# A change to a kernel

A Trainium2 kernel in Tile. Each change is traced through the code before it is run; then its result is given, and at the end why.

## The inputs

From the reference program:

~~~python
D_MODEL = 1024
BATCH = 1
SEQ = 256
DEPTH = 2
HEAD_DIM = 64
DSA_HEADS = 4
IDX_HEADS = 4
IDX_DIM = 32
DSA_TOPK = 256
MOBA_HEADS = 4
MOBA_BLOCK = 256
MOBA_TOPK = 3
MOBA_Q_CHUNK = 32
MLA_HEADS = 4
MLA_Q_LORA = 384
MLA_KV_LORA = 256
MLA_NOPE = 64
MLA_ROPE = 32
MLA_V = 64
ROPE_THETA = 10000.0
DIL_PATTERNS = ((128, 1), (512, 4), (2048, 16))
DIL_GROUPS = 3
DIL_HEADS = 4
N_BRANCH = 4
BRANCH_WIDTH = 4 * HEAD_DIM
D_FF = 2816
REL_BUCKETS = 32
REL_MAX_DIST = 2048
N_BIAS_HEADS = DSA_HEADS + MOBA_HEADS + DIL_GROUPS * DIL_HEADS
Q_BLOCK = 128
RMS_EPS = 1e-6
IN_SPLITS = (
    DSA_HEADS * HEAD_DIM,
    HEAD_DIM,
    HEAD_DIM,
    IDX_HEADS * IDX_DIM,
    IDX_DIM,
    IDX_HEADS,
    3 * MOBA_HEADS * HEAD_DIM,
    MLA_Q_LORA,
    MLA_KV_LORA,
    MLA_ROPE,
    3 * DIL_GROUPS * DIL_HEADS * HEAD_DIM,
    N_BRANCH * D_MODEL,
)
IN_WIDTH = sum(IN_SPLITS)
IN_OFFSETS = tuple(int(o) for o in np.cumsum(IN_SPLITS)[:-1])
_drawn_inputs = setup_inputs
def setup_inputs(seed: int = 0) -> dict:
    key = jax.random.key(seed)
    ks = jax.random.split(key, 17)
    def nrm(k, shape, scale):
        return scale * jax.random.normal(k, shape, jnp.float32)
    def gain(k, shape):
        return 1.0 + 0.05 * jax.random.normal(k, shape, jnp.float32)
    return {
        'x': nrm(ks[0], (BATCH, SEQ, D_MODEL), 1.0),
        'norm_gain': gain(ks[1], (DEPTH, 3, D_MODEL)),
        'w_in': nrm(ks[2], (DEPTH, D_MODEL, IN_WIDTH), D_MODEL ** -0.5),
        'b_gate': nrm(ks[3], (DEPTH, N_BRANCH, D_MODEL), 0.02),
        'qk_gain_a': gain(ks[4], (DEPTH, 2, HEAD_DIM)),
        'qk_gain_b': gain(ks[5], (DEPTH, 2, HEAD_DIM)),
        'qk_gain_c': gain(ks[6], (DEPTH, 2, MLA_NOPE + MLA_ROPE)),
        'qk_gain_d': gain(ks[7], (DEPTH, 2, HEAD_DIM)),
        'mla_norm_q': gain(ks[8], (DEPTH, MLA_Q_LORA)),
        'w_mla_uq': nrm(ks[9], (DEPTH, MLA_Q_LORA, MLA_HEADS * (MLA_NOPE + MLA_ROPE)), MLA_Q_LORA ** -0.5),
        'mla_norm_kv': gain(ks[10], (DEPTH, MLA_KV_LORA)),
        'w_mla_ukv': nrm(ks[11], (DEPTH, MLA_KV_LORA, MLA_HEADS * (MLA_NOPE + MLA_V)), MLA_KV_LORA ** -0.5),
        'w_branch': nrm(ks[12], (DEPTH, N_BRANCH, BRANCH_WIDTH, D_MODEL), BRANCH_WIDTH ** -0.5),
        'w_out': nrm(ks[13], (DEPTH, D_MODEL, D_MODEL), D_MODEL ** -0.5),
        'rel_bias': nrm(ks[14], (N_BIAS_HEADS, REL_BUCKETS), 0.5),
        'w_ffn_in': nrm(ks[15], (DEPTH, 2, D_MODEL, 2 * D_FF), D_MODEL ** -0.5),
        'w_ffn_out': nrm(ks[16], (DEPTH, 2, D_FF, D_MODEL), D_FF ** -0.5),
    }
def setup_inputs(seed=0):
    import zlib
    import numpy as np
    out = dict(_drawn_inputs(seed))
    spreads = {}
    factors = {'b_gate': 8.0,
     'qk_gain_a': 4.371,
     'qk_gain_b': 4.525,
     'qk_gain_c': 4.498,
     'qk_gain_d': 4.639,
     'mla_norm_q': 6.624,
     'mla_norm_kv': 3.935}
    for name, (base, spread) in spreads.items():
        noise = np.random.default_rng([zlib.crc32(name.encode()), seed]).standard_normal(out[name].shape)
        drawn = base * np.exp(spread * noise) if base else spread * noise
        out[name] = jnp.asarray(drawn.astype(out[name].dtype))
    for name, factor in factors.items():
        out[name] = (out[name] * factor).astype(out[name].dtype)
    return out
~~~

## The kernel

This version passes the check below. Parts that the changes do not touch are left out, as marked.

~~~python
from contextlib import ExitStack, contextmanager
import numpy as np
import concourse.bass as bass
import concourse.tile as tile
from concourse import mybir
from concourse._compat import with_exitstack
F32 = mybir.dt.float32
F32R = mybir.dt.float32r
AF = mybir.ActivationFunctionType
ALU = mybir.AluOpType
AX = mybir.AxisListType
PSUM = bass.MemoryType.PSUM
D = 1024
T = 256
NT = 2
DEPTH = 2
KC = 8
DFF = 2816
NFF = DFF // 128
INW = 8388
G0 = 4292
EPS = 1e-6
NEG = -1e30
CUT = -3e38
ORD = (1, 2, 0, 3)
GONE = -3.4028234663852886e38
NLINE = 21
LLEN = 384
TOPK = 64
def constants():
# ... lines 31 to 51 left out
    rope = np.concatenate([np.cos(ang), np.sin(ang)], axis=1).astype(np.float32)
    return {
        "onehot": onehot,
        "dmask": mask,
# ... lines 56 to 59 left out
def tile_trunk(ctx: ExitStack, tc: tile.TileContext, a: dict, out: bass.AP):
    nc = tc.nc
    const = ctx.enter_context(tc.tile_pool(name="const", bufs=1))
    raw_p = ctx.enter_context(tc.tile_pool(name="raw", bufs=5))
    hi_p = ctx.enter_context(tc.tile_pool(name="hi", bufs=3))
    lo_p = ctx.enter_context(tc.tile_pool(name="lo", bufs=3))
    h_p = ctx.enter_context(tc.tile_pool(name="h", bufs=1))
    wk = ctx.enter_context(tc.tile_pool(name="wk", bufs=2))
    sm = ctx.enter_context(tc.tile_pool(name="sm", bufs=4))
    dr = ctx.enter_context(tc.tile_pool(name="dr", bufs=1, space=bass.MemoryType.DRAM))
    pa = ctx.enter_context(tc.tile_pool(name="pa", bufs=1, space=PSUM))
    pm = ctx.enter_context(tc.tile_pool(name="pm", bufs=2, space=PSUM))
    pt = ctx.enter_context(tc.tile_pool(name="pt", bufs=2, space=PSUM))
    def f(ap):
        return ap.bitcast(F32)
    x = const.tile([128, NT, D], F32, name="x")
    def load_x(i):
        nc.sync.dma_start(out=x[:, i, :], in_=a["x"][0, i * 128:(i + 1) * 128, :])
    load_x(0)
    ident = const.tile([128, 128], F32, name="ident")
    nc.gpsimd.dma_start(out=ident[:], in_=a["ident"])
    ones = const.tile([128, 128], F32, name="ones")
    nc.vector.memset(ones[:], 1.0)
    gn = const.tile([128, DEPTH * 3, KC], F32, name="gn")
    rows = wk.tile([DEPTH * 3 * KC, 128], F32, name="rows", tag="av")
    nc.scalar.dma_start(out=rows[:], in_=a["norm_gain"].rearrange("l n (c p) -> (l n c) p", p=128))
    gp = pt.tile([128, 512], F32, name="pt", tag="pt")
    nc.tensor.transpose(gp[:, :DEPTH * 3 * KC], rows[:], ident[:DEPTH * 3 * KC, :DEPTH * 3 * KC])
    nc.vector.tensor_copy(gn[:].rearrange("p n c -> p (n c)"), gp[:, :DEPTH * 3 * KC])
    neg_half = const.tile([128, 16], F32, name="neg_half")
    nc.vector.memset(neg_half[:], -0.5)
    def rsqrt_mean(ss, n, count, by=None):
        ms = sm.tile([128, 16], F32, name="ms", tag="ms")
        nc.vector.tensor_scalar(out=ms[:, :n], in0=ss[:, :n], scalar1=1.0 / count, scalar2=EPS,
                                op0=ALU.mult, op1=ALU.add)
        rs = sm.tile([128, 16], F32, name="rs", tag="rs")
        nc.gpsimd.tensor_tensor(rs[:, :n], ms[:, :n], neg_half[:, :n], op=ALU.pow)
        if by is not None:
            nc.vector.tensor_scalar(out=rs[:, :n], in0=rs[:, :n], scalar1=by, scalar2=None, op0=ALU.mult)
        return rs
    def norm(l, n):
        hh = h_p.tile([128, KC, T], F32R, name="hh", tag="hh")
        hl = h_p.tile([128, KC, T], F32R, name="hl", tag="hl")
        rs = sm.tile([128, 16], F32, name="rt", tag="rt", bufs=2)
        rb = wk.tile([128, T], F32, name="rb", tag="rb", bufs=1)
        def main(i):
            xg = []
            for q in range(2):
                ps = pt.tile([128, 4, 128], F32, name="pt", tag="pt")
                for c in range(4):
                    nc.tensor.transpose(ps[:, c, :], x[:, i, (4 * q + c) * 128:(4 * q + c + 1) * 128], ident[:])
                xg.append(wk.tile([128, 4, 128], F32, name="xg", tag="pT"))
                g = gn[:, 3 * l + n, 4 * q:4 * q + 4].rearrange("p (c o) -> p c o", o=1)
                nc.vector.tensor_tensor(xg[q][:], ps[:], g.to_broadcast([128, 4, 128]), op=ALU.mult)
                nc.scalar.copy(hh[:, 4 * q:4 * q + 4, i * 128:i * 128 + 128], xg[q][:])
            for q in range(2):
                o = (slice(None), slice(4 * q, 4 * q + 4), slice(i * 128, i * 128 + 128))
                nc.vector.tensor_tensor(hl[o], xg[q][:], f(hh[o]), op=ALU.subtract)
        def stats(i):
            ss = sm.tile([128, 16], F32, name="ss", tag="ss")
            for h in range(2):
                junk = wk.tile([128, 512], F32, name="junk", tag="e", bufs=3)
                nc.scalar.activation(out=junk[:], in_=x[:, i, h * 512:(h + 1) * 512], func=AF.Square,
                                     scale=D ** -0.5, accum_out=ss[:, h:h + 1])
            ms = sm.tile([128, 16], F32, name="ms", tag="ms")
            nc.vector.scalar_tensor_tensor(out=ms[:, 0:1], in0=ss[:, 0:1], scalar=EPS, in1=ss[:, 1:2],
                                           op0=ALU.add, op1=ALU.add)
            nc.gpsimd.tensor_tensor(rs[:, i:i + 1], ms[:, 0:1], neg_half[:, 0:1], op=ALU.pow)
        def rows():
            for i in range(NT):
                dg = wk.tile([128, 128], F32, name="dg", tag="av")
                nc.vector.tensor_scalar(out=dg[:], in0=ident[:], scalar1=rs[:, i:i + 1], scalar2=None, op0=ALU.mult)
                ps = pt.tile([128, 128], F32, name="pt", tag="pt")
                nc.tensor.matmul(ps[:], lhsT=ones[:], rhs=dg[:], start=True, stop=True)
                nc.scalar.copy(rb[:, i * 128:(i + 1) * 128], ps[:])
        return main, stats, (hh, hl, rs, rb, rows)
    def raw_tile(name="raw"):
        return raw_p.tile([128, 2048], F32, name=name, tag="raw")
    NB = {"br": 2, "xn": 2}
    own = [("whi", "wlo", i) for i in range(3)]
    late = own + [("dq", "dk")]
    ends = late + [("br", "br"), ("xn", "xn")]
    wide = own + [("cq", "ck"), ("dq", "dk"), ("dv", "bqk"), ("aqk", "br"), ("xn", "xn")]
    used = {}
    def split(src, slots=own, eng=None):
        k, m = src.shape[1], src.shape[2]
        key = min(slots, key=lambda k: used.get(k, 0))
        ht, lt = key[:2]
        used[key] = max(used.values(), default=0) + 1
        if ht == "whi":
            hi = hi_p.tile([128, 1024], F32R, name="whi", tag="whi")
            lo = lo_p.tile([128, 1024], F32R, name="wlo", tag="wlo")
        else:
            hi = wk.tile([128, 1024], F32R, name="whi", tag=ht, bufs=NB.get(ht, 1))
            lo = wk.tile([128, 1024], F32R, name="wlo", tag=lt, bufs=NB.get(lt, 1))
        hv = hi[:, :k * m].rearrange("p (k m) -> p k m", k=k)
        lv = lo[:, :k * m].rearrange("p (k m) -> p k m", k=k)
        nc.scalar.copy(hv, src)
        (eng or nc.vector).tensor_tensor(lv, src, f(hv), op=ALU.subtract)
        return hv, lv
    def mm3(ps, lh, ll, rh, rl, start, stop):
        nc.tensor.matmul(ps, lhsT=lh, rhs=rh, start=start, stop=False)
        nc.tensor.matmul(ps, lhsT=lh, rhs=rl, start=False, stop=False)
        nc.tensor.matmul(ps, lhsT=ll, rhs=rh, start=False, stop=stop)
    pinned = (mybir.EngineType.PE, mybir.EngineType.Activation, mybir.EngineType.DVE)
    @contextmanager
    def in_order():
        traced = nc.cur_bb.bb.instructions
        n = len(traced)
        yield
        last = {}
        for ins in traced[n:]:
            e = ins.engine
            if e not in pinned:
                continue
            if e in last:
                tc.add_manual_dep(ins, last[e].name,
                                  mybir.DependencyInfo(mybir.DependencyClass.NoSync, mybir.DependencyReason.DATA),
                                  reason="in_order")
            last[e] = ins
    def ffn(l, s, nxt=None, aside=None):
# ... lines 181 to 184 left out
        def pair_tile():
            p = wk.tile([128, 2, T], F32R, name="act", tag="tg", bufs=6)
            return p[:, 0], p[:, 1]
        def load_up(j):
            rv = []
            for g in range(2):
                rv.append(raw_tile()[:].rearrange("p (k n) -> p k n", k=KC))
                c0 = g * DFF + j * 256
                if early:
                    for q in range(2):
                        nc.sync.dma_start(out=rv[g][:, 4 * q:4 * q + 4], in_=wi[:, 4 * q:4 * q + 4, c0:c0 + 256])
                        if j == g == q == 0:
                            load_x(1)
                else:
                    nc.sync.dma_start(out=rv[g], in_=wi[:, :, c0:c0 + 256])
            return rv
        def first(j):
            rv, w = load_up(j), []
            slots = wide if j or not s else ends
            def one(g, q):
                w.append(split(rv[g][:, 4 * q:4 * q + 4, :], slots, nc.gpsimd if j == 0 and (l or s) else None))
            return w, [lambda g=g, q=q: one(g, q) for g in range(2) for q in range(2)]
        def up_first(j, w):
            for c in range(2):
                act[2 * j + c] = pair_tile()
            for i in range(NT):
                t = slice(i * 128, (i + 1) * 128)
                ps = pm.tile([128, 2, T], F32, name="pm", tag="pm")
                for g in range(2):
                    for k in range(KC):
                        wh, wl = w[2 * g + k // 4]
                        mm3(ps[:, g, :], hh[:, k, t], hl[:, k, t], wh[:, k % 4, :], wl[:, k % 4, :],
                            k == 0, k == KC - 1)
                    if i == 0:
                        yield
                sl = wk.tile([128, T], F32, name="sl", tag="sl")
                nc.scalar.activation(out=sl[:], in_=ps[:, 0, :], func=AF.Silu, scale=rs[:, i:i + 1])
                av = wk.tile([128, T], F32, name="av", tag="av")
                nc.vector.scalar_tensor_tensor(out=av[:], in0=ps[:, 1, :], scalar=rs[:, i:i + 1], in1=sl[:],
                                               op0=ALU.mult, op1=ALU.mult)
                if j == i == 0:
                    while todo:
                        todo.pop(0)()
                pst = pt.tile([128, 4, 128], F32, name="pt", tag="pt")
                for c in range(2):
                    nc.tensor.transpose(pst[:, c, :], av[:, c * 128:(c + 1) * 128], ident[:])
                for c in range(2):
                    ah, al = act[2 * j + c]
                    nc.scalar.copy(ah[:, t], pst[:, c, :])
                    nc.vector.tensor_tensor(al[:, t], pst[:, c, :], f(ah[:, t]), op=ALU.subtract)
        def up(j, rv):
            for c in range(2):
                ps = pm.tile([128, 2, T], F32, name="pm", tag="pm")
                for g in range(2):
                    wh, wl = split(rv[g][:, :, c * 128:(c + 1) * 128], wide)
                    for k in range(KC):
                        mm3(ps[:, g, :], wh[:, k, :], wl[:, k, :], hh[:, k, :], hl[:, k, :],
                            k == 0, k == KC - 1)
                z = wk.tile([128, 2, T], F32, name="z", tag="pT")
                nc.vector.tensor_tensor(z[:], ps[:], rb[:].rearrange("p (o t) -> p o t", o=1)
                                        .to_broadcast([128, 2, T]), op=ALU.mult)
                sl = wk.tile([128, T], F32, name="sl", tag="sl")
                nc.scalar.activation(out=sl[:], in_=z[:, 0, :], func=AF.Silu)
                av = wk.tile([128, T], F32, name="av", tag="av")
                nc.vector.tensor_tensor(av[:], z[:, 1, :], sl[:], op=ALU.mult)
                ah, al = pair_tile()
                nc.scalar.copy(ah, av[:])
                nc.gpsimd.tensor_tensor(al, av[:], f(ah), op=ALU.subtract)
                act[2 * j + c] = (ah, al)
        wcur = {}
        last = []
        def grow(i):
            for h in range(2):
                xs = x[:, i, h * 512:(h + 1) * 512]
                nc.vector.scalar_tensor_tensor(out=xs, in0=acc[2 * i + h][:], scalar=0.5, in1=xs,
                                               op0=ALU.mult, op1=ALU.add)
                if nxt is None:
                    nc.sync.dma_start(out=out[0, i * 128:(i + 1) * 128, h * 512:(h + 1) * 512], in_=xs)
        def down_w(m):
            if m % 2 == 0:
                wcur["raw"] = raw_tile()[:].rearrange("p (m n) -> p m n", m=2)
                nc.sync.dma_start(out=wcur["raw"], in_=wo[:, m:m + 2, :])
            return split(wcur["raw"][:, m % 2:m % 2 + 1, :], wide)
        def down(m, w, i):
            wh, wl = w
            ah, al = act[m]
            for h in range(2):
                t = slice(i * 128, (i + 1) * 128)
                n = slice(h * 512, (h + 1) * 512)
                mm3(acc[2 * i + h][:], ah[:, t], al[:, t], wh[:, 0, n], wl[:, 0, n], m == 0, m == NFF - 1)
        w0, todo = first(0)
        w1, more = first(1)
        todo += more
        hh, hl, rs, rb, rows = yield todo
        yield from up_first(0, w0)
        rows()
        acc = [pa.tile([128, 512], F32, name=f"acc{j}", tag=f"a{j}") for j in range(4)]
        for j in range(1, NFF // 2):
            if j < 2:
                for _ in up_first(j, w1):
                    pass
            else:
                up(j, load_up(j))
            if aside and j == 3:
                aside()
            for m in ((2 * j - 4, 2 * j - 3) if j > 1 else ()):
                w = down_w(m)
                for i in range(NT):
                    down(m, w, i)
        for m in range(NFF - 4, NFF):
            last.append((m, down_w(m)))
        join(lambda: [down(m, w, 0) for m, w in last], lambda: grow(0),
             [lambda m=m, w=w: down(m, w, 1) for m, w in last], lambda: grow(1), nxt, 4)
    def join(rows0, grow0, tail, grow1, nxt, early):
        if nxt is None:
# ... lines 300 to 303 left out
            grow1()
            return
        block, l, n = nxt
        todo = next(block)
        for _ in range(early):
            todo.pop(0)()
        with in_order():
            rows0()
            grow0()
            main, stats, h = norm(l, n)
            tail[0]()
            main(0)
            todo.pop(0)()
            for t in tail[1:]:
                t()
            grow1()
            block.send(h)
            main(1)
            todo.pop(0)()
            stats(0)
            next(block)
            stats(1)
    bias = const.tile([128, NLINE, T], F32, name="bias")
    gT = const.tile([128, 96], F32, name="gT")
    rope = const.tile([128, NT, 32], F32, name="rope")
    gc = const.tile([128, 2, DEPTH, 96], F32, name="gc")
    def setup():
        oh = wk.tile([32, LLEN], F32, name="oh", tag="xn")
        tc.keep_in_program_order(nc.scalar.dma_start(out=oh[:], in_=a["onehot"]))
        rb = wk.tile([32, 32], F32, name="rb", tag="sl")
        nc.vector.memset(rb[:], 0.0)
        tc.keep_in_program_order(nc.scalar.dma_start(out=rb[0:20, :], in_=a["rel_bias"]))
        dm = wk.tile([NLINE, LLEN], F32, name="dm", tag="e", bufs=3)
        tc.keep_in_program_order(nc.scalar.dma_start(out=dm[:], in_=a["dmask"]))
        ps = pt.tile([128, 512], F32, name="pt", tag="pt")
        nc.tensor.transpose(ps[:32, :32], rb[:], ident[:32, :32])
        rbt = wk.tile([32, 32], F32, name="rbt", tag="av")
        nc.vector.tensor_copy(rbt[:], ps[:32, :32])
        ps = pt.tile([128, 512], F32, name="pt", tag="pt")
        nc.tensor.matmul(ps[:NLINE, :LLEN], lhsT=rbt[:, :NLINE], rhs=oh[:], start=True, stop=True)
        line = wk.tile([NLINE, LLEN], F32, name="line", tag="e", bufs=3)
        nc.vector.tensor_tensor(line[:], ps[:NLINE, :LLEN], dm[:], op=ALU.add)
        ld = dr.tile([NLINE, LLEN], F32, name="ld")
        tc.keep_in_program_order(nc.sync.dma_start(out=ld[:], in_=line[:]))
        rep = dr.tile([NLINE, 128, LLEN], F32, name="rep")
        rv = rep[:]
        lv = ld[:]
        src = bass.AP(tensor=lv.tensor, offset=lv.offset, ap=[[LLEN, NLINE], [0, 128], [1, LLEN]])
        tc.keep_in_program_order(nc.sync.dma_start(out=rep[:], in_=src))
        src = bass.AP(tensor=rv.tensor, offset=rv.offset + 127, ap=[[LLEN - 1, 128], [128 * LLEN, NLINE], [1, T]])
        tc.keep_in_program_order(nc.sync.dma_start(out=bias[:], in_=src))
        def load(dst, src):
            tc.keep_in_program_order(nc.scalar.dma_start(out=dst, in_=src))
# ... lines 357 to 361 left out
        gr = wk.tile([96, 128], F32, name="gr", tag="sl")
# ... lines 363 to 369 left out
        ps = pt.tile([128, 512], F32, name="pt", tag="pt")
        nc.tensor.transpose(ps[:, :96], gr[:], ident[:96, :96])
        nc.vector.tensor_copy(gT[:], ps[:, :96])
        nc.vector.tensor_scalar(out=gT[:, 0:64], in0=gT[:, 0:64], scalar1=0.5, scalar2=None, op0=ALU.mult)
# ... lines 374 to 379 left out
    def head_rsqrt(v, nh, w, by=None):
        sq = wk.tile([128, 512], F32, name="sq", tag="e", bufs=3)
        sv = sq[:, :nh * w].rearrange("p (h c) -> p h c", c=w)
        nc.scalar.activation(out=sv, in_=v, func=AF.Square, scale=1.0 if by is None else by)
        ss = sm.tile([128, 16], F32, name="ss", tag="ss")
        nc.vector.tensor_reduce(out=ss[:, :nh], in_=sv, axis=AX.X, op=ALU.add)
        return rsqrt_mean(ss, nh, w, by)
    def bc(r, n, w):
        return r[:, :n].rearrange("p (h o) -> p h o", o=1).to_broadcast([128, n, w])
    def mixer(l, nxt):
        wi = a["w_in"][l].rearrange("(k p) n -> p k n", p=128)
        turn = [0]
        def gcol(j, qk):
            c = 64 + 4 * j + 2 * l + qk
            return gT[:, c:c + 1]
        def tiles():
            turn[0] += 2
            return [pa.tile([128, 512], F32, name="zp", tag=f"a{(turn[0] + i) % 4}") for i in range(NT)]
        def weights(c0, n, slots=own, pool=()):
            for q in range(2):
                rv = raw_tile()[:, :4 * n].rearrange("p (k n) -> p k n", k=4)
                nc.sync.dma_start(out=rv, in_=wi[:, 4 * q:4 * q + 4, c0:c0 + n])
                for e in range(2):
                    yield split(rv[:, 2 * e:2 * e + 2, :], slots, nc.gpsimd if 2 * q + e in pool else None)
        def part(ps, n, i, e, w):
            t = slice(i * 128, (i + 1) * 128)
            wh, wl = w
            for k in range(2):
                kk = 2 * e + k
                mm3(ps[:, :n], hh[:, kk, t], hl[:, kk, t], wh[:, k, :], wl[:, k, :], kk == 0, kk == KC - 1)
        def project(c0, n, use, pool=(), w=None):
            ps = tiles()
            for e, w in enumerate(w or weights(c0, n, own, pool)):
                for i in range(NT):
                    part(ps[i], n, i, e, w)
            for i in range(NT):
                use(i, ps[i])
        g0, g1 = weights(804, 512, wide, (0, 1, 2, 3)), weights(0, 384, wide)
        w0, w1 = [], []
        todo = [lambda: w0.append(next(g0))] * 4 + [lambda: w1.append(next(g1))] * 4
        hh, hl, rt, rb, rows = yield todo
        ps0 = tiles()
        for i in range(NT):
            for e in range(4):
                part(ps0[i], 512, i, e, w0[e])
                if i == 0 and e % 2:
                    yield
            if i == 0:
                while todo:
                    todo.pop(0)()
        rows()
        def transposed(dst, src, i, ncol, gain=None):
            done = 0
            while done < ncol:
                n = min(4, ncol - done)
                ps = pt.tile([128, 4, 128], F32, name="pt", tag="pt")
                for c in range(n):
                    nc.tensor.transpose(ps[:, c, :], src[:, (done + c) * 128:(done + c + 1) * 128], ident[:])
                o = dst[:, done:done + n, i * 128:(i + 1) * 128]
                if gain is None:
                    nc.scalar.copy(o, ps[:, :n])
                else:
                    nc.scalar.activation(out=o, in_=ps[:, :n], func=AF.Copy, scale=gain)
                done += n
        def heads(i, ps, c0, nh, dst, gain):
            v = ps[:, c0:c0 + nh * 64].rearrange("p (h c) -> p h c", c=64)
            rs = head_rsqrt(v, nh, 64, rt[:, i:i + 1])
            zn = wk.tile([128, 512], F32, name="zn", tag="pT")
            nc.vector.tensor_tensor(zn[:, :nh * 64].rearrange("p (h c) -> p h c", c=64), v, bc(rs, nh, 64),
                                    op=ALU.mult)
            transposed(dst, zn, i, nh // 2, gain)
        def values(i, ps, c0, nh, dst, h0=0):
            v = ps[:, c0:c0 + nh * 64].rearrange("p (h c) -> p h c", c=64)
            nc.vector.tensor_scalar(out=dst[:, i, h0:h0 + nh, 0:64], in0=v, scalar1=rt[:, i:i + 1], scalar2=None,
                                    op0=ALU.mult)
        def value_tile(name, nh):
            v = wk.tile([128, NT, nh, 65], F32, name=name, tag=name, bufs=1)
            nc.gpsimd.memset(v[:, :, :, 64:65], 1.0)
            return v
        def new(name, n, rows=128):
            return wk.tile([rows, n, T], F32, name=name, tag=name, bufs=1)
        brh, brl = {}, {}
        def softmax_pv(i, logits, pv, o, h):
            mx = sm.tile([128, 16], F32, name="mx", tag="mx")
            e = wk.tile([128, 768], F32, name="e", tag="e", bufs=3)
            off = 0
            for j, (ps, b) in enumerate(logits):
                n = int(np.prod(ps.shape[1:]))
                ev = e[:, off:off + n]
                if len(ps.shape) == 3:
                    ev = ev.rearrange("p (g s) -> p g s", g=ps.shape[1])
                nc.vector.tensor_tensor_reduce(out=ev, in0=ps, in1=b, scale=1.0, scalar=CUT, op0=ALU.add,
                                               op1=ALU.max, accum_out=mx[:, j:j + 1])
                off += n
            nm = sm.tile([128, 16], F32, name="nm", tag="nm")
# ... lines 475 to 477 left out
            p = e
            nc.scalar.activation(out=p[:, :off], in_=e[:, :off], func=AF.Exp, bias=nm[:, 0:1])
            nb = off // 128
            pT = wk.tile([128, 6, 128], F32, name="pT", tag="pT")
            done = 0
            while done < nb:
                n = min(4, nb - done)
                ps = pt.tile([128, 4, 128], F32, name="pt", tag="pt")
                for c in range(n):
                    nc.tensor.transpose(ps[:, c, :], p[:, (done + c) * 128:(done + c + 1) * 128], ident[:])
                if h % 2:
                    nc.scalar.copy(pT[:, done:done + n, :], ps[:, :n, :])
                else:
                    nc.vector.tensor_copy(pT[:, done:done + n, :], ps[:, :n, :])
                done += n
            for j in range(nb):
                nc.tensor.matmul(o[:, h, :], lhsT=pT[:, j, :], rhs=pv(j), start=j == 0, stop=j == nb - 1)
        def finish(n, i, o):
            rz = sm.tile([128, 16], F32, name="rz", tag="rz")
            nc.vector.reciprocal(out=rz[:, :4].rearrange("p (h o) -> p h o", o=1), in_=o[:, :, 64:65])
            y = wk.tile([128, 256], F32, name="bo", tag="sl")
            nc.vector.tensor_tensor(y[:].rearrange("p (h c) -> p h c", c=64), o[:, :, 0:64], bc(rz, 4, 64),
                                    op=ALU.mult)
            if n not in brh:
                br = wk.tile([128, 2, 2, T], F32R, name="br", tag="br")
                brh[n], brl[n] = br[:, 0], br[:, 1]
            ps = pt.tile([128, 4, 128], F32, name="pt", tag="pt")
            for c in range(2):
                nc.tensor.transpose(ps[:, c, :], y[:, c * 128:(c + 1) * 128], ident[:])
            s = (slice(None), slice(None), slice(i * 128, i * 128 + 128))
            nc.scalar.copy(brh[n][s], ps[:, :2, :])
            nc.vector.tensor_tensor(brl[n][s], ps[:, :2, :], f(brh[n][s]), op=ALU.subtract)
        def pair(t, h):
            return t[64 * (h % 2):64 * (h % 2) + 64, h // 2, :]
        aqk, bqk = new("aqk", 4), new("bqk", 4)
        aq, ak, iq = aqk[:, 0:2], aqk[:, 2:3], aqk[:, 3:4]
        bq, bk = bqk[:, 0:2], bqk[:, 2:4]
        av = value_tile("av_a", 1)
        ik = new("ik", 1)
        iw = wk.tile([128, NT, 4], F32, name="iw", tag="iw", bufs=1)
        bv = value_tile("bv", 4)
        def use_a(i, ps):
            v = ps[:, 0:320].rearrange("p (h c) -> p h c", c=64)
            rs = head_rsqrt(v, 5, 64, rt[:, i:i + 1])
            zn = wk.tile([128, 512], F32, name="zn", tag="pT")
            zv = zn[:].rearrange("p (h c) -> p h c", c=64)
            nc.vector.tensor_tensor(zv[:, 0:5], v, bc(rs, 5, 64), op=ALU.mult)
            nc.gpsimd.tensor_copy(zv[:, 5:6], zv[:, 4:5])
            transposed(aq, zn, i, 2, gcol(0, 0))
            transposed(ak, zn[:, 256:384], i, 1, gcol(0, 1))
            values(i, ps, 320, 1, av)
        def use_ib(i, ps):
            zi = wk.tile([128, 256], F32, name="zi", tag="e", bufs=3)
            r = rt[:, i:i + 1]
            nc.vector.tensor_scalar(out=zi[:, 0:128], in0=ps[:, 0:128], scalar1=r, scalar2=None, op0=ALU.mult)
            nc.vector.tensor_scalar(out=zi[:, 128:256].rearrange("p (r c) -> p r c", r=4),
                                    in0=ps[:, 128:160].rearrange("p (o c) -> p o c", o=1).to_broadcast([128, 4, 32]),
                                    scalar1=r, scalar2=None, op0=ALU.mult)
            nc.vector.tensor_scalar(out=iw[:, i, :], in0=ps[:, 160:164], scalar1=r, scalar2=0.5, op0=ALU.mult,
                                    op1=ALU.mult)
            transposed(iq, zi, i, 1)
            transposed(ik, zi[:, 128:256], i, 1)
            heads(i, ps, 164, 4, bq, gcol(1, 0))
        def use_b(i, ps):
            heads(i, ps, 0, 4, bk, gcol(1, 1))
            values(i, ps, 256, 4, bv)
# ... lines 544 to 548 left out
        def indexer():
            for i in range(NT):
                n = 128 * (i + 1)
                o = 256 - n
                sc = wk.tile([128, T], F32, name="sc", tag=f"sc{i}", bufs=1)
                for h in range(4):
                    hp = slice(32 * h, 32 * h + 32)
                    ps = pt.tile([128, 512], F32, name="pt", tag="pt")
                    nc.tensor.matmul(ps[:, :n], lhsT=iq[hp, 0, i * 128:(i + 1) * 128], rhs=ik[hp, 0, :n],
                                     start=True, stop=True, tile_position=(32 * h, 0))
                    rl = wk.tile([128, T], F32, name="rl", tag="sl")
                    nc.scalar.activation(out=rl[:, :n], in_=ps[:, :n], func=AF.Relu, scale=32.0 ** -0.5)
                    if h == 0:
                        nc.vector.tensor_scalar(out=sc[:, :n], in0=rl[:, :n], scalar1=iw[:, i, 0:1], scalar2=None,
                                                op0=ALU.mult)
                    else:
                        nc.vector.scalar_tensor_tensor(out=sc[:, :n], in0=rl[:, :n], scalar=iw[:, i, h:h + 1],
                                                       in1=sc[:, :n], op0=ALU.mult, op1=ALU.add)
                    yield
                nc.vector.tensor_tensor(sc[:, :n], sc[:, :n], bias[:, 20, o:], op=ALU.add)
                for _ in range(TOPK // 8):
                    m8 = sm.tile([128, 16], F32, name="m8", tag="m8")
                    nc.vector.max(out=m8[:, :8], in_=sc[:, :n])
                    nc.vector.match_replace(out=sc[:, :n], in_to_replace=m8[:, :8], in_values=sc[:, :n],
                                            imm_value=GONE)
                    yield
                nc.vector.tensor_scalar(out=sc[:, :n], in0=sc[:, :n], scalar1=GONE, scalar2=NEG,
                                        op0=ALU.not_equal, op1=ALU.mult)
                sel[i] = sc
                yield
        cqh, cql = (wk.tile([128, 3, T], F32R, name="cqs", tag="xn") for _ in range(2))
        cks = wk.tile([128, 2, 2, T], F32R, name="cks", tag="br")
        ckh, ckl = cks[:, 0], cks[:, 1]
        kr = wk.tile([128, NT, 32], F32, name="kr", tag="kr", bufs=1)
        def latent(i, ps, w, hi, lo, g0):
            sq = wk.tile([128, 512], F32, name="sq", tag="e", bufs=3)
            ss = sm.tile([128, 16], F32, name="ss", tag="ss")
            nc.scalar.activation(out=sq[:, :w], in_=ps[:, :w], func=AF.Square, scale=rt[:, i:i + 1],
                                 accum_out=ss[:, 0:1])
            rs = rsqrt_mean(ss, 1, w, rt[:, i:i + 1])
            zn = wk.tile([128, 512], F32, name="zn", tag="pT")
            nc.vector.tensor_scalar(out=zn[:, :w], in0=ps[:, :w], scalar1=rs[:, 0:1], scalar2=None, op0=ALU.mult)
            pst = pt.tile([128, 4, 128], F32, name="pt", tag="pt")
            for c in range(w // 128):
                nc.tensor.transpose(pst[:, c, :], zn[:, c * 128:(c + 1) * 128], ident[:])
            t = slice(i * 128, (i + 1) * 128)
            for c in range(w // 128):
                g = gT[:, g0 + c:g0 + c + 1]
                nc.scalar.activation(out=hi[:, c, t], in_=pst[:, c, :], func=AF.Copy, scale=g)
                nc.vector.scalar_tensor_tensor(out=lo[:, c, t], in0=pst[:, c, :], scalar=g, in1=f(hi[:, c, t]),
                                               op0=ALU.mult, op1=ALU.subtract)
        def use_cq(i, ps):
            latent(i, ps, 384, cqh, cql, 76 + 3 * l)
        def use_ckv(i, ps):
            latent(i, ps, 256, ckh, ckl, 82 + 2 * l)
            nc.vector.tensor_scalar(out=kr[:, i, :], in0=ps[:, 256:288], scalar1=rt[:, i:i + 1], scalar2=None,
                                    op0=ALU.mult)
        project(1316, 384, use_cq)
        project(1700, 288, use_ckv)
        cq = wk.tile([96, 4, T], F32, name="cq", tag="cq", bufs=1)
        ck = wk.tile([96, 4, T], F32, name="ck", tag="ck", bufs=1)
        cv = value_tile("cv", 4)
        def rope_heads(i, v, g, dst):
            rs = head_rsqrt(v, 4, 96)
            zn = wk.tile([128, 512], F32, name="zn", tag="pT")
            z = zn[:, :384].rearrange("p (h c) -> p h c", c=96)
            nc.vector.tensor_tensor(z, v, bc(rs, 4, 96), op=ALU.mult)
            gb = g.rearrange("p (o c) -> p o c", o=1).to_broadcast([128, 4, 96])
            nc.vector.tensor_tensor(z, z, gb, op=ALU.mult)
            cs = rope[:, i, 0:16].rearrange("p (o c) -> p o c", o=1).to_broadcast([128, 4, 16])
            sn = rope[:, i, 16:32].rearrange("p (o c) -> p o c", o=1).to_broadcast([128, 4, 16])
            ro = wk.tile([128, 4, 4, 16], F32, name="ro", tag="av")
            x1, x2 = z[:, :, 64:80], z[:, :, 80:96]
# ... lines 622 to 625 left out
            nc.vector.tensor_tensor(x1, ro[:, 0], ro[:, 1], op=ALU.subtract)
            nc.vector.tensor_tensor(x2, ro[:, 2], ro[:, 3], op=ALU.add)
            pst = pt.tile([128, 4, 128], F32, name="pt", tag="pt")
            for h in range(4):
                nc.tensor.transpose(pst[:96, h, :], z[:, h, :], ident[:])
            nc.scalar.copy(dst[:, :, i * 128:(i + 1) * 128], pst[:96])
        def lora():
# ... lines 633 to 640 left out
            for i in range(NT):
                t = slice(i * 128, (i + 1) * 128)
                ps = pm.tile([128, 512], F32, name="pm", tag="pm")
                for k in range(3):
                    mm3(ps[:, :384], cqh[:, k, t], cql[:, k, t], uqh[k], uql[k], k == 0, k == 2)
                qv = ps[:, :384].rearrange("p (h c) -> p h c", c=96)
                rope_heads(i, qv, gc[:, 0, l, :], cq)
                ps = pm.tile([128, 512], F32, name="pm", tag="pm")
                for k in range(2):
                    mm3(ps[:], ckh[:, k, t], ckl[:, k, t], ukh[:, k, :], ukl[:, k, :], k == 0, k == 1)
                pv = ps[:].rearrange("p (h c) -> p h c", c=128)
                kf = wk.tile([128, 4, 96], F32, name="kf", tag="e", bufs=3)
                nc.vector.tensor_copy(kf[:, :, 0:64], pv[:, :, 0:64])
                nc.gpsimd.tensor_copy(kf[:, :, 64:96],
                                      kr[:, i, :].rearrange("p (o c) -> p o c", o=1).to_broadcast([128, 4, 32]))
                nc.vector.tensor_copy(cv[:, i, :, 0:64], pv[:, :, 64:128])
                rope_heads(i, kf[:], gc[:, 1, l, :], ck)
        dq, dk = new("dq", 6), new("dk", 6)
        project(1988, 512, lambda i, ps: heads(i, ps, 0, 8, dq[:, 0:4], gcol(2, 0)))
        def use_dqk(i, ps):
            heads(i, ps, 0, 4, dq[:, 4:6], gcol(2, 0))
            heads(i, ps, 256, 4, dk[:, 0:2], gcol(2, 1))
        project(2500, 512, use_dqk)
        project(3012, 512, lambda i, ps: heads(i, ps, 0, 8, dk[:, 2:6], gcol(2, 1)))
        lora()
        dv = value_tile("dv", 12)
        project(3524, 512, lambda i, ps: values(i, ps, 0, 8, dv))
        project(4036, 256, lambda i, ps: values(i, ps, 0, 4, dv, 8))
        def s_tile():
            turn[0] += 1
            return pa.tile([128, 512], F32, name="sl", tag=f"a{turn[0] % 3}")[:]
        def att_tile(n, i, one):
            o = pa.tile([128, 4, 65], F32, name="ov", tag="a3")
            for h in range(4):
                one(i, h, o)
            finish(n, i, o)
        def plain(q_of, k_of, v, vh, bias_of):
            def one(i, h, o):
                n = 128 * (i + 1)
                ps = s_tile()
                nc.tensor.matmul(ps[:, :n], lhsT=q_of(h)[:, i * 128:(i + 1) * 128], rhs=k_of(h)[:, :n],
                                 start=True, stop=True)
                softmax_pv(i, [(ps[:, :n], bias_of(i, h)[:, :n])], lambda j: v[:, j, vh(h), :], o, h)
            return one
        def bias_a(i, h):
            n = 128 * (i + 1)
            b = wk.tile([128, T], F32, name="ba", tag="sl")
            nc.gpsimd.tensor_tensor(b[:, :n], bias[:, h, 256 - n:], sel[i][:, :n], op=ALU.add)
            return b
# ... lines 690 to 716 left out
        yts = [wk.tile([128, 4, T], F32, name="yt", tag="xn") for _ in range(2)]
        def gates(n, beside=()):
            beside = iter(beside)
            for q in range(4):
# ... lines 721 to 723 left out
                ps = pm.tile([128, 2, T], F32, name="pm", tag="pm")
# ... lines 725 to 730 left out
                t = wk.tile([128, 2, T], F32, name="tg", tag="tg", bufs=6)
# ... lines 732 to 737 left out
        def merge(n, tg, yh=None, yl=None):
            rv = raw_tile()[:].rearrange("p (k n) -> p k n", k=2)
            nc.sync.dma_start(out=rv, in_=a["w_branch"][l, n].rearrange("(k p) n -> p k n", p=128))
            for q in range(4):
# ... lines 742 to 744 left out
                ps = pm.tile([128, 2, T], F32, name="pm", tag="pm")
# ... lines 746 to 763 left out
        for j, n in enumerate(ORD):
# ... lines 765 to 768 left out
            if n == ORD[-1]:
                yh = [wk.tile([128, 4, T], F32R, name="yh", tag=t, bufs=1) for t in ("cq", "ck")]
                yl = [wk.tile([128, 4, T], F32R, name="yl", tag=t, bufs=1) for t in ("aqk", "bqk")]
# ... lines 772 to 774 left out
        def out_part(ps, i, h, e):
            t = slice(i * 128, (i + 1) * 128)
            wh, wl = w[4 * h + e]
            for k in range(2):
                kk = 2 * e + k
                mm3(ps[:], yh[kk // 4][:, kk % 4, t], yl[kk // 4][:, kk % 4, t], wh[:, k, :], wl[:, k, :],
                    kk == 0, kk == KC - 1)
        def add(ps, i, h):
            xs = x[:, i, h * 512:(h + 1) * 512]
            nc.vector.tensor_tensor(xs, ps[:], xs, op=ALU.add)
        ps = [[pa.tile([128, 512], F32, name="xo", tag=f"a{2 * h + i}") for i in range(NT)] for h in range(2)]
# ... lines 786 to 797 left out
        def rows0():
            for i in range(NT):
                out_part(ps[1][i], i, 1, 0)
            for e in range(1, 4):
                out_part(ps[1][0], 0, 1, e)
# ... lines 803 to 809 left out
    main, stats, h = norm(0, 0)
    todo = next(blocks[0])
# ... lines 812 to 824 left out
_INS = ['x', 'norm_gain', 'w_in', 'b_gate', 'qk_gain_a', 'qk_gain_b', 'qk_gain_c', 'qk_gain_d', 'mla_norm_q',
        'w_mla_uq', 'mla_norm_kv', 'w_mla_ukv', 'w_branch', 'w_out', 'rel_bias', 'w_ffn_in', 'w_ffn_out']
_OUTS = [((1, 256, 1024), 'float32')]
def kernel(**inputs):
# ... lines 829 to 837 left out
    for name, v in given.items():
        arrays[f"in_{name}_dram"] = v
        args[name] = nc.dram_tensor(f"in_{name}_dram", v.shape, _mybir.dt.from_np(v.dtype), kind="ExternalInput").ap()
    outs = []
    for i, (shape, dtype) in enumerate(_OUTS):
        dt = _mybir.dt.from_np(_np.dtype(dtype))
        outs.append(nc.dram_tensor(f"out_{i}_dram", shape, dt, kind="ExternalOutput").ap())
# ... lines 845 to 850 left out
~~~

## The check

Each version is built for the chip and then run in the instruction-level simulator with its race detector on. The run must end, and the outputs must be finite and agree with the reference within bounds. A version can fail by a data race, a semaphore race, a deadlock, NaN or inf, wrong values, a read of memory that it has not written, or a refusal by the build. The simulator fills memory that was never written with NaN and refuses most reads of bytes that still belong to an earlier tile. Tile gives a tile its slot at its first write; tiles of one tag take their slots in the order in which the code first writes them, while other ready work may be reordered; a deadlock over slots is found when the kernel is built.

## Change 1, to the kernel above

~~~diff
--- before.py
+++ after.py
@@ -98,8 +98,8 @@
             nc.vector.tensor_scalar(out=rs[:, :n], in0=rs[:, :n], scalar1=by, scalar2=None, op0=ALU.mult)
         return rs
     def norm(l, n):
-        hh = h_p.tile([128, KC, T], F32R, name="hh", tag="hh")
-        hl = h_p.tile([128, KC, T], F32R, name="hl", tag="hl")
+        h2 = h_p.tile([128, 2, KC, T], F32R, name="h2", tag="h2")
+        hh, hl = h2[:, 0], h2[:, 1]
         rs = sm.tile([128, 16], F32, name="rt", tag="rt", bufs=2)
         rb = wk.tile([128, T], F32, name="rb", tag="rb", bufs=1)
         def main(i):
@@ -132,7 +132,7 @@
                 ps = pt.tile([128, 128], F32, name="pt", tag="pt")
                 nc.tensor.matmul(ps[:], lhsT=ones[:], rhs=dg[:], start=True, stop=True)
                 nc.scalar.copy(rb[:, i * 128:(i + 1) * 128], ps[:])
-        return main, stats, (hh, hl, rs, rb, rows)
+        return main, stats, (h2, rs, rb, rows)
     def raw_tile(name="raw"):
         return raw_p.tile([128, 2048], F32, name=name, tag="raw")
     NB = {"br": 2, "xn": 2}
@@ -161,6 +161,11 @@
         nc.tensor.matmul(ps, lhsT=lh, rhs=rh, start=start, stop=False)
         nc.tensor.matmul(ps, lhsT=lh, rhs=rl, start=False, stop=False)
         nc.tensor.matmul(ps, lhsT=ll, rhs=rh, start=False, stop=stop)
+    def mm2(ps, wh, wl, r2, start, stop):
+        parts = [lambda: nc.tensor.matmul(ps, lhsT=wh, rhs=r2, start=start, stop=stop),
+                 lambda: nc.tensor.matmul(ps[:, 0], lhsT=wl, rhs=r2[:, 0], start=False, stop=False)]
+        for p in reversed(parts) if stop else parts:
+            p()
     pinned = (mybir.EngineType.PE, mybir.EngineType.Activation, mybir.EngineType.DVE)
     @contextmanager
     def in_order():
@@ -234,19 +239,24 @@
                     nc.vector.tensor_tensor(al[:, t], pst[:, c, :], f(ah[:, t]), op=ALU.subtract)
         def up(j, rv):
             for c in range(2):
-                ps = pm.tile([128, 2, T], F32, name="pm", tag="pm")
+                ps = []
                 for g in range(2):
+                    pool, tag = (pm, "pm") if g == 0 else (pt, "pt")
+                    ps.append(pool.tile([128, 2, T], F32, name=tag, tag=tag))
                     wh, wl = split(rv[g][:, :, c * 128:(c + 1) * 128], wide)
                     for k in range(KC):
-                        mm3(ps[:, g, :], wh[:, k, :], wl[:, k, :], hh[:, k, :], hl[:, k, :],
-                            k == 0, k == KC - 1)
-                z = wk.tile([128, 2, T], F32, name="z", tag="pT")
-                nc.vector.tensor_tensor(z[:], ps[:], rb[:].rearrange("p (o t) -> p o t", o=1)
-                                        .to_broadcast([128, 2, T]), op=ALU.mult)
-                sl = wk.tile([128, T], F32, name="sl", tag="sl")
-                nc.scalar.activation(out=sl[:], in_=z[:, 0, :], func=AF.Silu)
-                av = wk.tile([128, T], F32, name="av", tag="av")
-                nc.vector.tensor_tensor(av[:], z[:, 1, :], sl[:], op=ALU.mult)
+                        mm2(ps[g][:], wh[:, k, :], wl[:, k, :], h2[:, :, k, :], k == 0, k == KC - 1)
+                def both(g, by, name):
+                    z = wk.tile([128, 2, T], F32, name="z", tag="pT")
+                    nc.vector.tensor_tensor(z[:], ps[g][:], by[:].rearrange("p (o t) -> p o t", o=1)
+                                            .to_broadcast([128, 2, T]), op=ALU.mult)
+                    r = wk.tile([128, T], F32, name=name, tag=name)
+                    nc.vector.tensor_tensor(r[:], z[:, 0], z[:, 1], op=ALU.add)
+                    return r
+                sl = both(0, rb, "sl")
+                nc.scalar.activation(out=sl[:], in_=sl[:], func=AF.Silu)
+                nc.gpsimd.tensor_tensor(sl[:], sl[:], rb[:], op=ALU.mult)
+                av = both(1, sl, "av")
                 ah, al = pair_tile()
                 nc.scalar.copy(ah, av[:])
                 nc.gpsimd.tensor_tensor(al, av[:], f(ah), op=ALU.subtract)
@@ -275,7 +285,8 @@
         w0, todo = first(0)
         w1, more = first(1)
         todo += more
-        hh, hl, rs, rb, rows = yield todo
+        h2, rs, rb, rows = yield todo
+        hh, hl = h2[:, 0], h2[:, 1]
         yield from up_first(0, w0)
         rows()
         acc = [pa.tile([128, 512], F32, name=f"acc{j}", tag=f"a{j}") for j in range(4)]
@@ -417,7 +428,8 @@
         g0, g1 = weights(804, 512, wide, (0, 1, 2, 3)), weights(0, 384, wide)
         w0, w1 = [], []
         todo = [lambda: w0.append(next(g0))] * 4 + [lambda: w1.append(next(g1))] * 4
-        hh, hl, rt, rb, rows = yield todo
+        h2, rt, rb, rows = yield todo
+        hh, hl = h2[:, 0], h2[:, 1]
         ps0 = tiles()
         for i in range(NT):
             for e in range(4):
~~~

### Trace

1. The hunks, in order.
- `norm`: tiles `hh` and `hl` (tags "hh", "hl") become one tile `h2 [128, 2, KC, T]`, tag "h2", with `hh, hl = h2[:, 0], h2[:, 1]`.
- `norm` return: the tuple passed to the blocks goes from five items to four.
- `mm2` is new: one 512-column matmul and one 256-column matmul into the same bank, order reversed when `stop`.
- `up`: one "pm" bank per `c` becomes one "pm" bank (g=0) plus one "pt" bank (g=1). `both` uses tags "pT", "sl" and "av". Silu becomes in place, and a GpSimd multiply by `rb` is added.
- `ffn` and `mixer`: four-item unpack, then `hh` and `hl` are rebuilt as views.

2. Space of `h2`. Each old tile held 8·256·4 = 8192 bytes per partition, together 16384; `h2` holds 2·8·256·4 = 16384. `h_p` has `bufs=1`, so the total is unchanged. The new `z` is 2·256·4 = 2048 bytes under tag "pT", whose `pT` tile already needs 3072. `r` is 1024 bytes, the same as the former `sl` and `av`. No growth.

3. Are all bytes of `h2` written before `up` reads them? `main(i)` writes `hh[:, 4 * q:4 * q + 4, i * 128:i * 128 + 128]` for i, q in {0, 1}, and `hl[o]` over the same ranges. Together these cover 2 halves × 8 chunks × 256 columns. `up` starts at j=2, after `up_first` has run for both token halves, which itself needs `main(1)` for i=1. The writers use F32R views, and the reader `h2[:, :, k, :]` takes F32R from the same tile. Covered.

4. Does joining two tiles into one slot create a circular wait? The next `norm` first writes `h2` in `main(0)`, inside `join`. Its slot needs all readers of the previous `h2` finished. In an ffn these are the matmuls of `up_first` and `up`, all emitted in the j loop before `join`. The `tail` entries there read `act[m]` and weight splits, not `h2`. In the mixer the printed readers (`part`) come before `join`; `gates` is partly left out, so its exact reads are not claimed, but previous `hh` and `hl` had the same one-slot limit. `in_order` links only instructions traced inside `join`, in code order, so no edge points back to a reader of the old tile. No cycle is visible.

5. `mm2`, run by hand, KC=8.
- k=0: `start=True, stop=False`; the wide matmul goes first. `lhsT=wh` is [128,128], `rhs` is [128,2,256], output [128,2,256] = 512 fp32 = 2048 bytes, exactly one bank. It clears the bits and overwrites all 512 columns. Then `wl` times `r2[:, 0]` adds onto columns 0–255, whose bits are now set.
- k=3: wide with neither flag, then narrow. Both accumulate.
- k=7: reversed, so narrow goes first with `start=False`, then wide with `stop=True`. The last matmul covers the full bank.

`start` and `stop` never coincide, so the reversed order never puts the narrow one ahead of the clear. The Trainium skill's PSUM page states that `first_mm` clears the bits of the whole bank in the written quadrants and later matmuls add where the bit is set. Here only one group lives in each bank, whereas the old `up` placed two sequential groups in one.

6. Is the wide matmul's operand legal? The moving limit on the skill's TensorE page is 128×512 for all dtypes; the two runs of 256 make 512. The partition dimension is dim 0 and the step of the next dimension is KC·T = 2048 elements inside the same partition row of 4096, so it stays inside the tile. Stationary is 128 columns. Closed by those shapes.

7. Values. After k=7, `ps[g][:, 0]` holds wh·hh + wl·hh and `ps[g][:, 1]` holds wh·hl, the same three products as `mm3`. `both(0, rb, "sl")` gives rb·(sum), the old `z[:, 0]`. Silu follows, then `sl` times `rb`. `both(1, sl, "av")` gives up_sum·silu·rb, which equals the old `z[:, 1]`·silu up to fp32 rounding. Is `rb` applied twice to the gate output? No: once inside Silu for the gate, once for the up half. Correct.

8. PSUM slots. Banks: "a0" to "a3" 4, pm 2, pt 2, total 8. With c=0: one pm slot and one pt slot; c=1: one of each again; the next j needs a slot of each that has been released. A pt bank for g=1 is freed by the DVE multiply in `both(1)`. That needs `sl`, which comes from g=0's finished bank, ACT and GpSimd. None of those waits on a later pt tile.

9. Can `aside` at j=3, if it runs `setup`, interleave badly with "pt"? Its tiles are created and consumed wholly between `up(3)` and the following downs. `up(4)`'s g=1 bank takes its slot after those, and each setup tile's readers are emitted before that point. The dependencies run forward in code order. Some waiting on DMAs is possible, with no backward edge shown. The caller of `aside` and part of `setup` are left out.

10. New instructions on their engines.
- DVE `z`: one PSUM input and one SBUF broadcast, legal.
- DVE add of `z[:, 0]` and `z[:, 1]`: two SBUF inputs, both starting at partition 0, so no quadrant mismatch.
- ACT Silu in place over identical addresses.
- GpSimd `sl * rb`: SBUF only, so its PSUM ban is respected; each core reads its own partitions.

Chain add → Silu → multiply → DVE multiply crosses engines on tile `sl`, and Tile issues those semaphores from the tile accesses.

11. Life of `rb`, "sl" and "av". `rows()` writes `rb` after `up_first(0)` and before j=2; the next write is the next block's `rows()`, after all ups. Tags "sl" and "av" have two slots, and each tile is read only within its own `c` iteration. "pT" has two slots for the two `z`; each is released by its add. No slot of "sl", "av" or "pT" is held across iterations.

12. Names. `up` closes over `h2`, assigned in `ffn` before the j loop; `hh` and `hl` remain for `up_first` and `part`. `join` passes `h` whole by `block.send(h)`, and both receivers unpack four. `both` uses `ps` within the same iteration. The first `send` at the end is left out.

13. Weighing. No fault was found. The riskiest new access is the 512-column matmul mixed with a narrow one in the same bank; it is closed by the wide matmul carrying `start` at k=0 and by `reversed(parts) if stop` at k=7. The second risk, the extra "pt" bank, is closed by its prompt release in `both(1)`. The forecast is a pass, with residual doubt only for left-out lines.

Verdict before the run: it passes the check (chance of passing: 87 in 100).

### Result

The version passed the check. It also gave the right result on a Trainium2 chip.

## Why change 1 passed

A near version was refused by the build:

~~~text
AssertionError: tensor_tensor: in0 and in1 cannot both be in PSUM; an instruction reads at most one non-scalar input from PSUM (copy one to SBUF first)
  line 853, in kernel: tile_trunk(tc, args, *outs)
  line 830, in tile_trunk: for _ in b:
  line 293, in ffn: up(j, load_up(j))
  line 249, in up: nc.vector.tensor_tensor(z[:, g], ps[:, 0], ps[:, 1], op=ALU.add)
~~~

From that version to this one:

~~~diff
--- before.py
+++ after.py
@@ -240,17 +240,22 @@
         def up(j, rv):
             for c in range(2):
-                z = wk.tile([128, 2, T], F32, name="z", tag="pT")
+                ps = []
                 for g in range(2):
                     pool, tag = (pm, "pm") if g == 0 else (pt, "pt")
-                    ps = pool.tile([128, 2, T], F32, name=tag, tag=tag)
+                    ps.append(pool.tile([128, 2, T], F32, name=tag, tag=tag))
                     wh, wl = split(rv[g][:, :, c * 128:(c + 1) * 128], wide)
                     for k in range(KC):
-                        mm2(ps[:], wh[:, k, :], wl[:, k, :], h2[:, :, k, :], k == 0, k == KC - 1)
-                    nc.vector.tensor_tensor(z[:, g], ps[:, 0], ps[:, 1], op=ALU.add)
-                    nc.vector.tensor_tensor(z[:, g], z[:, g], rb[:], op=ALU.mult)
-                sl = wk.tile([128, T], F32, name="sl", tag="sl")
-                nc.scalar.activation(out=sl[:], in_=z[:, 0, :], func=AF.Silu)
-                av = wk.tile([128, T], F32, name="av", tag="av")
-                nc.vector.tensor_tensor(av[:], z[:, 1, :], sl[:], op=ALU.mult)
+                        mm2(ps[g][:], wh[:, k, :], wl[:, k, :], h2[:, :, k, :], k == 0, k == KC - 1)
+                def both(g, by, name):
+                    z = wk.tile([128, 2, T], F32, name="z", tag="pT")
+                    nc.vector.tensor_tensor(z[:], ps[g][:], by[:].rearrange("p (o t) -> p o t", o=1)
+                                            .to_broadcast([128, 2, T]), op=ALU.mult)
+                    r = wk.tile([128, T], F32, name=name, tag=name)
+                    nc.vector.tensor_tensor(r[:], z[:, 0], z[:, 1], op=ALU.add)
+                    return r
+                sl = both(0, rb, "sl")
+                nc.scalar.activation(out=sl[:], in_=sl[:], func=AF.Silu)
+                nc.gpsimd.tensor_tensor(sl[:], sl[:], rb[:], op=ALU.mult)
+                av = both(1, sl, "av")
                 ah, al = pair_tile()
                 nc.scalar.copy(ah, av[:])
~~~

The place where this change could most easily break is the folding of the two PSUM halves that `mm2` leaves in one bank: columns 0–255 hold wh·hh + wl·hh, columns 256–511 hold wh·hl, and the two must be added.

The near version added them straight from PSUM with `nc.vector.tensor_tensor(z[:, g], ps[:, 0], ps[:, 1], op=ALU.add)`. The build refused exactly that line: "in0 and in1 cannot both be in PSUM". The rule is in the message, and the Trainium skill's PSUM page agrees: a VectorE instruction takes at most one tensor input from PSUM, and a second one reads as zeros with no error. So on a chip the wh·hl term would likely be lost (not run).

In the passing version `both` first writes `z` in SBUF from `ps[g][:]` and the broadcast of `by`, one PSUM input and one SBUF input. Only then does `nc.vector.tensor_tensor(r[:], z[:, 0], z[:, 1], op=ALU.add)` add two SBUF halves. Scaling before the sum is sound because both halves take the same factor.

The accumulation itself holds because the 512-column matmul comes first at k=0 and carries `start`. Through `reversed(parts) if stop` it comes last at k=7, so the matmul with `stop` is the last one into the bank.

The trace in hindsight. Step 10 decided it: `z` has "one PSUM input and one SBUF broadcast", and the add reads two SBUF inputs. Steps 5 and 7 give the sums.

One step has false words. Step 4 says that the matmuls of `up_first` and `up` are "all emitted in the j loop before `join`". Those of `up_first(0, w0)` are emitted before that loop, and where the block is entered through `join`, some of them inside that preceding `join`, by `block.send(h)` and `next(block)`. They still come before the block's own `join`, so the conclusion stands.

Step 13 ranked the mixed-width matmul as riskiest, not the two-half add where the near version fell. Steps 4, 9 and 12 touched left-out lines of `gates`, `setup` and the end; the pass settles the slot doubt of 8 and 9 for the build.

To carry over. When a change splits one accumulation into two column ranges of PSUM that must be added later, check that the VectorE add does not take both inputs from PSUM; for a `tensor_tensor` add of the two, one half must reach SBUF first.
